# A change to a kernel

A Trainium2 kernel in raw Bass. Each change is traced through the code before it is run; then its result is given, and at the end why.

## The inputs

From the reference program:

~~~python
D_MODEL = 1024
BATCH = 1
SEQ = 4096
DEPTH = 1
N_MEM = 256
D_MIX = D_MODEL
D_GLA = D_MIX // 2
GLA_HEADS = 4
GLA_DK = (D_GLA // 2) // GLA_HEADS
GLA_DV = D_GLA // GLA_HEADS
GLA_RANK = 16
GLA_NORMALIZER = 16.0
CHUNK = 64
D_POOL = D_MIX // 4
POOL_WINDOWS = (2, 4, 8, 16)
POOL_GROUP = D_POOL // len(POOL_WINDOWS)
D_MEM = D_MIX - D_GLA - D_POOL
MEM_HEADS = 4
MEM_DH = D_MEM // MEM_HEADS
EPS = 1e-6
SPLIT_SIZES = (
    GLA_HEADS * GLA_DK,
    GLA_HEADS * GLA_DK,
    D_GLA,
    GLA_RANK,
    D_GLA,
    D_POOL,
    D_POOL,
    D_MEM,
    D_MEM,
)
D_IN = int(sum(SPLIT_SIZES))
SPLIT_IDX = [int(i) for i in np.cumsum(SPLIT_SIZES)[:-1]]
kernel_name = "hybrid_gla_pool_memxattn_block"
_drawn_inputs = setup_inputs
def setup_inputs(seed: int = 0) -> dict:
    key = jax.random.key(seed)
    ks = jax.random.split(key, 14)
    f = jnp.float32
    return {
        "x": jax.random.normal(ks[0], (BATCH, SEQ, D_MODEL), f),
        "mem": jax.random.normal(ks[1], (BATCH, N_MEM, D_MODEL), f),
        "norm_g": 1.0 + 0.02 * jax.random.normal(ks[2], (D_MODEL,), f),
        "w_in": jax.random.normal(ks[3], (D_MODEL, D_IN), f) * D_MODEL ** -0.5,
        "w_gk_up": jax.random.normal(ks[4], (GLA_RANK, GLA_HEADS * GLA_DK), f) * GLA_RANK ** -0.5,
        "b_gk": 0.01 * jax.random.normal(ks[5], (GLA_HEADS * GLA_DK,), f),
        "gla_norm_g": 1.0 + 0.02 * jax.random.normal(ks[6], (GLA_DV,), f),
        "pool_w": jax.random.normal(ks[7], (len(POOL_WINDOWS), POOL_GROUP, POOL_GROUP), f) * POOL_GROUP ** -0.5,
        "pool_scale": 1.0 + 0.02 * jax.random.normal(ks[8], (D_POOL,), f),
        "mem_norm_g": 1.0 + 0.02 * jax.random.normal(ks[9], (D_MODEL,), f),
        "w_mem_kv": jax.random.normal(ks[10], (D_MODEL, 2 * D_MEM), f) * D_MODEL ** -0.5,
        "w_out": jax.random.normal(ks[11], (D_MIX, D_MODEL), f) * D_MIX ** -0.5,
        "final_g": 1.0 + 0.02 * jax.random.normal(ks[12], (D_MODEL,), f),
    }
def setup_inputs(seed=0):
    import zlib
    import numpy as np
    out = dict(_drawn_inputs(seed))
    spreads = {}
    factors = {'norm_g': 3.26,
     'b_gk': 52.401,
     'gla_norm_g': 194.51,
     'pool_scale': 110.64,
     'mem_norm_g': 63.144,
     'final_g': 24.219}
    for name, (base, spread) in spreads.items():
        noise = np.random.default_rng([zlib.crc32(name.encode()), seed]).standard_normal(out[name].shape)
        drawn = base * np.exp(spread * noise) if base else spread * noise
        out[name] = __import__('jax').numpy.asarray(drawn.astype(out[name].dtype))
    for name, factor in factors.items():
        out[name] = (out[name] * factor).astype(out[name].dtype)
    return out
~~~

## The kernel

This version passes the check below. Parts that the changes do not touch are left out, as marked.

~~~python
from contextlib import ExitStack
import numpy as np
import concourse.bass as bass
from concourse import mybir
ALU = mybir.AluOpType
ACT = mybir.ActivationFunctionType
AX = mybir.AxisListType
F32 = mybir.dt.float32
F16 = mybir.dt.float16
I32 = mybir.dt.int32
BF16 = mybir.dt.bfloat16
P = 128
D = 1024
KT = D // P
TB = 256
NT = TB // P
CHUNK = 64
# ... lines 18 to 20 left out
DV = 128
RANK = 16
NPAIR = HEADS // 2
NMEM = 256
MT = NMEM // P
HALO = 16
EPS = 1e-6
# ... lines 28 to 40 left out
EXP_LN = "natural_log_exp_and_others"
O_X, O_XS, O_MIX, O_T, O_U, O_QB = 0, 8192, 24576, 32768, 41216, 43392
O_KD, O_KE, O_V, O_GATE, O_MHL = 47488, 49536, 51584, 55680, 63872
O_KAB, O_ST, O_S, O_Y, O_QM, O_SG, O_TP, O_END = 72064, 76160, 80256, 85376, 89472, 91520, 95616, 103808
QK, GV, UM, GG, PM = range(5)
# ... lines 46 to 49 left out
WO_SLOT = ((7, 0, 1, 2), (6, 3, 4, 5))
# ... lines 51 to 76 left out
def x_base(n):
    if isinstance(n, int) and n <= WHOLE:
        return 2 * n
    return XPARTS * n - 4 * WHOLE
# ... lines 81 to 86 left out
def hybrid_block(nc, xt, x, memt, w_qk, w_v, w_qm, w_g, w_p, w_ut, w_gk_up, vecs, pool_w, counts, w_mem, w_out,
                 final_g, out):
    NB = xt.shape[0]
    ctx = ExitStack()
    with ctx:
        def sb(name, shape, dt):
            return ctx.enter_context(nc.sbuf_tensor(name, shape, dt))
        def sem(name):
            return ctx.enter_context(nc.semaphore(name))
# ... lines 96 to 105 left out
        fg = sb("fg", [P, D], F32)
# ... lines 107 to 111 left out
        eps = sb("eps", [P, 2], F32)
        sca = sb("sca", [P, 88], F32)
# ... lines 114 to 117 left out
        rsum = sb("rsum", [P, 8], F32)
        wmx = sb("wmx", [P, KT], F32)
        small = sb("small", [P, 16], F32)
# ... lines 121 to 126 stand in the diff
            ap = arena[:, off // 4:(off + size) // 4]
            if dt != F32:
                ap = ap.bitcast(dt)
            if len(shape) == 2:
                ap = ap.rearrange("p (a b) -> p a b", b=shape[1])
            if len(shape) == 3:
                ap = ap.rearrange("p (a b c) -> p a b c", b=shape[1], c=shape[2])
            if len(shape) == 4:
                ap = ap.rearrange("p (a b c d) -> p a b c d", b=shape[1], c=shape[2], d=shape[3])
            return ap
        gg_d = nc.dram_tensor("gate_parts", (P, NPROD + 1, 2048), F16).ap()
        pm_d = nc.dram_tensor("side_parts", (P, NPROD + 1, 2048), F16).ap()
        fold_d = nc.dram_tensor("fold_parts", (P, KT, 256), F32).ap()
        wo_d = nc.dram_tensor("out_parts", (P, 2, 4, 2, 2, 512), F16).ap()
        xb = view(O_X, [KT, TB], F32)
        xs = view(O_XS, [2, 2, 4, 512], F16)
        mixed = view(O_MIX, [KT, TB], F32)
        sq = view(O_MIX, [KT, TB], F32)
        ta = view(O_T, [2, TB], F32)
        tm = view(O_T + 2048, [2, TB], F32)
        tb = view(O_T + 4096, [2, TB], F32)
        te = view(O_T + 6144, [2, TB], F32)
        lrs = view(O_KE, [TB], F32)
# ... lines 150 to 155 stand in the diff
        qb = view(O_QB, [NPAIR, 2, TB], F32)
        kd = view(O_KD, [NPAIR, TB], F32)
        ke = view(O_KE, [NPAIR, TB], F32)
        osq = [view(o, [2, TB], F32) for o in (O_KD, O_KE)]
        v = view(O_V, [NT, 512], F32)
        gate = view(O_GATE, [KT, TB], F32)
        mhl = view(O_MHL, [2, KT, TB], F16)
        pt = view(O_XS + 8192, [NPAIR, 8, TB], F16)
        ket = view(O_KAB, [NT, HEADS, DK], F32)
        sT = view(O_ST, [NT, 2 * NPAIR, P], F32)
        S = view(O_S, [NC + 1, NPAIR, P], F32)
        yb = view(O_Y, [D], F32)
# ... lines 168 to 208 left out
        wo = [[ring[:, s, :].rearrange("p (r k c) -> p r k c", r=2, k=2) for s in half] for half in WO_SLOT]
# ... lines 210 to 240 left out
        bank = [ctx.enter_context(nc.psum_tensor(f"bank{i}", [P, 512], F32)) for i in range(8)]
# ... lines 242 to 249 left out
        def col(n):
            return sca[:, n:n + 1]
        sw, iw, sc_in = sca[:, 0:5], sca[:, 8:13], sca[:, 16:21]
        s_o, i_o, s_m, i_m, sc_q, sc_out, e_tmp, m_tmp = (col(n) for n in range(24, 32))
        s_vk, i_vk, e_vk, m_vk = (sca[:, n:n + 2] for n in (32, 34, 36, 38))
        s_v, s_k, i_v, i_k = (col(n) for n in (32, 33, 34, 35))
        sc_ms, sc_neg, s_g, i_g, e_g, m_g, sc_x, g_top = (col(n) for n in range(40, 48))
        gx = sca[:, 48:56]
        e_w, m_w, w_top, qm_s = sca[:, 56:61], sca[:, 64:69], sca[:, 72:82], sca[:, 82:83]
        all_w = [bank[b][:, g:g + 1] for g, b in ((QK, 7), (GV, 7), (UM, 5), (GG, 2), (PM, 5))]
        all_g, all_vk, all_o = bank[5][:, 7:8], bank[2][:, 8:10], bank[7][:, 16:24]
        scale = {QK: (sc_q, sc_in[:, QK:QK + 1]), UM: (sc_in[:, UM:UM + 1], qm_s),
                 GG: (sc_in[:, GG:GG + 1], sc_in[:, GG:GG + 1]), PM: (sc_in[:, PM:PM + 1], sc_in[:, PM:PM + 1])}
        c_out = {QK: (qtmp, kd), UM: (ub[:, :, HALO:], qtmp), GG: (gate[:, 0:2, :], gate[:, 2:4, :]),
                 PM: (gate[:, 4:6, :], gate[:, 6:8, :])}
        d_vec, d_late, d_up, d_mem, d_wut, d_x, d_res, d_store = (
            sem(n) for n in ("d_vec", "d_late", "d_up", "d_mem", "d_wut", "d_x", "d_res", "d_store"))
        d_slot = [sem(f"d_slot{s}") for s in range(SLOTS)]
        d_kept, d_fold, d_fg, d_new, d_new0, d_raw = (
            sem(n) for n in ("d_kept", "d_fold", "d_fg", "d_new", "d_new0", "d_raw"))
        d_tile = [sem(f"d_tile{n}") for n in range(STAGES + 1)]
        d_wot = [sem(f"d_wot{n}") for n in range(4)]
        d_wqk, d_wv, d_wqm, d_wg, d_wp = (sem(n) for n in ("d_wqk", "d_wv", "d_wqm", "d_wg", "d_wp"))
        built, ident_ok, zeroed, kept, mem_sq, mem_sum, mem_ms, mem_rs, mem_n = (
            sem(n) for n in ("built", "ident_ok", "zeroed", "kept", "mem_sq", "mem_sum", "mem_ms", "mem_rs",
                             "mem_n"))
        mem_kv, fold_done, fold_out = (sem(n) for n in ("mem_kv", "fold_done", "fold_out"))
        max_in, w_sq, w_tot, tops, o_sq2 = (sem(n) for n in ("max_in", "w_sq", "w_tot", "tops", "o_sq2"))
        g_ready, w_scaled, kv_scaled, o_scaled = (sem(n) for n in ("g_ready", "w_scaled", "kv_scaled", "o_scaled"))
# ... lines 279 to 281 left out
        pe_f = {QK: sem("pe_qk"), UM: sem("pe_um"), GG: sem("pe_gg"), PM: sem("pe_pm")}
        cp = {QK: sem("cp_qk"), UM: sem("cp_um"), GG: sem("cp_gg"), PM: sem("cp_pm")}
        ad = {QK: sem("ad_qk"), UM: sem("ad_um"), GG: sem("ad_gg"), PM: sem("ad_pm")}
        qm_hi, qm_lo = (sem(n) for n in ("qm_hi", "qm_lo"))
        pe_lr, pe_logit, pe_v, pe_out, pe_ket, pe_sc, pe_ms, pe_st, pe_rb = (
            sem(n) for n in ("pe_lr", "pe_logit", "pe_v", "pe_out", "pe_ket", "pe_sc", "pe_ms", "pe_st", "pe_rb"))
        pe_pt, pe_o, pe_msq, pe_pv = (sem(n) for n in ("pe_pt", "pe_o", "pe_msq", "pe_pv"))
        lr_out, sp_ok, ex_ok, v_out, gate_out, y_nm, x_sq = (
            sem(n) for n in ("lr_out", "sp_ok", "ex_ok", "v_out", "gate_out", "y_nm", "x_sq"))
        ket_out, p_exp, p_hi, rb_st, x_hi, o_sq, o_st, m_hi = (
            sem(n) for n in ("ket_out", "p_exp", "p_hi", "rb_st", "x_hi", "o_sq", "o_st", "m_hi"))
        z_ok, gk_ok, b_ok, bl_ok, q_ok, dec_ok, kd_ok, ke_ok, pooled, y_add, y_ok = (
            sem(n) for n in ("z_ok", "gk_ok", "b_ok", "bl_ok", "q_ok", "dec_ok", "kd_ok", "ke_ok", "pooled",
                             "y_add", "y_ok"))
        sT_ok, max_ok, nmax_ok, rs_ok, s_ok, pt_out, xn_ok, og_ok, mix_g, mix_m, mix_p, mmax_ok, m_lo = (
            sem(n) for n in ("sT_ok", "max_ok", "nmax_ok", "rs_ok", "s_ok", "pt_out", "xn_ok", "og_ok",
                             "mix_g", "mix_m", "mix_p", "mmax_ok", "m_lo"))
# ... lines 299 to 304 stand in the diff
            step(1, False, True, False)
            step(2, False, False, False)
            step(3, False, False, False)
            with eng.Fori(WHOLE, NB - 1) as i:
                step(i, False, False, False)
            step(NB - 1, False, False, True)
            tail(NB)
        def is_whole(i):
            return isinstance(i, int) and i < WHOLE
        def makes_gates(i):
            return isinstance(i, int) and i == WHOLE - 2
        def makes_queries(i):
            return isinstance(i, int) and i == WHOLE - 1
# ... lines 318 to 326 left out
        def _(sp):
# ... lines 328 to 368 left out
            def tile_out(k):
                sp.wait_ge(lo_o, k + 1)
                sp.dma_start(wo_d[:, :, k // 2, :, k % 2, :], wot[k % 4]).then_inc(d_wot[k % 4], 16)
# ... lines 372 to 384 left out
            def residual(j, t):
                if isinstance(j, int) and j == 0 and t == 0:
                    sp.wait_ge(lo_o, KT)
                else:
                    sp.wait_ge(d_store, (j * NT + t) * 16)
                sp.dma_start(yb, x[bass.ds(j * TB + t * P, P), :]).then_inc(d_res, 16)
            def store(j, t):
                sp.wait_ge(y_ok, j * NT + t + 1)
                sp.dma_start(out[bass.ds(j * TB + t * P, P), :], yb).then_inc(d_store, 16)
            def step(i, first, second, last):
                if not last:
                    sp.wait_ge(x_hi, x_base(i + 1))
# ... lines 397 to 402 stand in the diff
                    sp.wait_ge(lo_wv, 2)
                    sp.wait_ge(lo_c, LATER[QK] + 4)
# ... lines 405 to 414 left out
                    for n in range(2 * STAGES, KT):
                        tile_in(n)
                    for k in range(4):
                        tile_again(k)
                    return
# ... lines 420 to 428 stand in the diff
                    if makes_gates(i):
                        for n in range(8):
# ... lines 431 to 434 left out
                    residual(i - 1, 0)
# ... lines 436 to 457 left out
                store(i - 1, 0)
                residual(i - 1, 1)
                if second or makes_gates(i):
                    sp.wait_ge(pe_out, 4 * i - 1)
                    whole_in(GG, gg_d, (0, 1, 2))
                    whole_in(PM, pm_d, (3,))
                    sp.wait_ge(pe_out, 4 * i)
                    whole_in(GG, gg_d, (3,))
                    whole_in(PM, pm_d, (0, 1, 2))
                elif not last:
                    sp.wait_ge(pe_out, 4 * i - 1)
                    gates_in((0, 1, 2))
                    sides_in((0,))
                    sp.wait_ge(pe_out, 4 * i)
# ... lines 472 to 481 stand in the diff
            def rms_sum(n):
                pe.wait_ge(sq_add, 3 * (n + 1))
                nc.tensor.matmul(bank[3][:, 0:TB], ones[:, :], sq[:, 0, :], start=True, stop=True).then_inc(pe_rb, 1)
            def total(g):
                pe.wait_ge(w_sq, 2 * (g + 1))
                nc.tensor.matmul(all_w[g], ones[:, :], w_top[:, 2 * g:2 * g + 1], start=True, stop=False)
                nc.tensor.matmul(all_w[g], ones[:, :], w_top[:, 2 * g + 1:2 * g + 2], start=False,
# ... lines 489 to 492 left out
            def memory_kv():
                pe.wait_ge(d_mem, 32)
                pe.wait_ge(mem_n, KT)
                for j in range(2):
                    for k in range(KT):
                        mm = nc.tensor.matmul(bank[6][:, j * NMEM:(j + 1) * NMEM], wmraw[:, k, j * P:(j + 1) * P],
# ... lines 499 to 502 left out
                for j in range(MT):
                    for k in range(KT):
                        mm = nc.tensor.matmul(bank[7][:, j * 256:(j + 1) * 256], memb[:, k, j * P:(j + 1) * P],
                                              wmraw[:, k, 256:512], start=k == 0, stop=k == KT - 1)
                mm.then_inc(mem_kv, 1)
            def fold_pool():
                pe.wait_ge(d_wut, 16)
                pe.wait_ge(d_up, 32)
                for n in range(KT // 2):
                    if n >= 2:
                        pe.wait_ge(fold_out, n - 1)
                    for k in (2 * n, 2 * n + 1):
                        for g in range(2):
                            mm = nc.tensor.matmul(bank[4 + 2 * (n % 2)][:, (k % 2) * 256 + g * P:(k % 2) * 256 + g * P + P],
# ... lines 517 to 523 left out
            def split(ap, tiles, parts):
                last = (tiles - 1, 2)
                for k in range(tiles):
                    for n, (a, b) in enumerate(((0, 0), (0, 1), (1, 0))):
                        lhs, rhs = parts(k, a, b)
                        mm = nc.tensor.matmul(ap, lhs, rhs, start=k == 0 and n == 0, stop=(k, n) == last)
# ... lines 530 to 576 left out
            def out_proj(j, n, arrived=None):
                t, h = n // 2, n % 2
                if n == 0:
                    pe.wait_ge(m_hi, j + 1)
                    pe.wait_ge(m_lo, j + 1)
                if n >= 2:
                    pe.wait_ge(y_add, 4 * j + n + 3)
                if arrived is not None and t == 0:
                    for s in WO_SLOT[h]:
                        pe.wait_ge(d_slot[s], 16 * loads("out", arrived, s))
                split(bank[h][:, :], KT, lambda k, p, r: (mhl[:, p, k, t * P:(t + 1) * P],
                                                          wo[h][k // 2][:, r, k % 2, :])).then_inc(pe_out, 1)
# ... lines 589 to 591 left out
            def bank_free(i, first, b):
                if first:
                    return
                pe.wait_ge(y_add, 4 * i - 1 + b)
            def step(i, first, second, last):
# ... lines 597 to 818 left out
                for p in range(NPAIR):
                    for m in range(MT):
                        for n, (a, b) in enumerate(((0, 0), (0, 1), (1, 0))):
                            for h in range(2):
                                c = (2 * p + h) * 64
                                mm = nc.tensor.matmul(bank[2][64 * h:64 * h + 64, p * TB:(p + 1) * TB],
                                                      vm[:, a, m, c:c + 64], pt[:, p, (h * MT + m) * 2 + b, :],
                                                      start=m == 0 and n == 0, stop=m == MT - 1 and n == 2)
                mm.then_inc(pe_pv, 1)
                if last:
# ... lines 829 to 831 left out
                else:
                    quarter(3)
                    head_ms(0)
# ... lines 835 to 844 stand in the diff
        @block.scalar
        def _(act):
# ... lines 847 to 849 left out
            nc.scalar.preload_act_table_set(EXP_LN)
            act.wait_ge(built, 3)
            def mem_squares():
                act.wait_ge(d_mem, 32)
                act.wait_ge(xn_ok, 2)
                nc.scalar.activation(msq, memb, ACT.Square).then_inc(mem_sq, 1)
            def mem_rstd():
                act.wait_ge(mem_ms, 1)
                nc.scalar.activation(rmem, bank[2][:, 0:NMEM], ACT.Ln, bias=eps[:, 0:1],
                                     scale=1.0 / D).then_inc(mem_rs, 1)
                act.wait_ge(mem_rs, 1)
                nc.scalar.activation(rmem, rmem, ACT.Exp, scale=-0.5).then_inc(mem_rs, 1)
            def sum_squares(g, count):
# ... lines 863 to 866 left out
                for h in range(2):
                    if h:
                        act.wait_ge(w_sq, 2 * g + 1)
                    nc.scalar.activation(shade[g], ap[h], ACT.Square,
                                         accum_out=w_top[:, 2 * g + h:2 * g + h + 1]).then_inc(w_sq, 1)
# ... lines 872 to 895 left out
            def weights_hi(g, chunks):
                act.wait_ge(w_scaled, g + 1)
                for c in chunks:
                    nc.scalar.activation(whole_parts[g][c][:, 0, :, :], block_of(g, c // 2, c % 2), ACT.Copy,
                                         scale=sw[:, g:g + 1]).then_inc(hi_c, 1)
# ... lines 901 to 918 left out
            def values_hi():
                act.wait_ge(kv_scaled, 1)
                nc.scalar.activation(vm[:, 0, :, :], vraw, ACT.Copy, scale=s_v).then_inc(hi_vk, 1)
                for h in range(2):
                    r = slice(64 * h, 64 * h + 64)
                    for half in range(2):
                        nc.scalar.activation(kst[64 * half:64 * half + 64, :, h, 0, :], kraw[r, :, :], ACT.Copy,
                                             scale=s_k[r, :]).then_inc(hi_vk, 1)
# ... lines 927 to 932 left out
            def tile_square(k):
                act.wait_ge(d_tile[k % STAGES], 16 * (k // STAGES + 1))
                if k:
                    act.wait_ge(o_sq2, k)
                nc.scalar.activation(shadow, stage[k % STAGES], ACT.Square, scale=o_gain[:, k:k + 1],
                                     accum_out=wmx[:, k:k + 1]).then_inc(o_sq2, 1)
# ... lines 939 to 947 left out
            def early_copies(i, g):
                act.wait_ge(pe_f[g], 3 * i + 1)
                nc.scalar.activation(tp[LANE[g]][0], region3(g, "a"), ACT.Copy, scale=scale[g][0]).then_inc(cp[g], 1)
                nc.scalar.activation(tp[LANE[g]][1], region3(g, "b"), ACT.Copy, scale=scale[g][1]).then_inc(cp[g], 1)
            def second_copy(i, g):
                act.wait_ge(pe_f[g], 3 * i + 2)
                nc.scalar.activation(tp[LANE[g]][2], region3(g, "a"), ACT.Copy, scale=scale[g][0]).then_inc(cp[g], 1)
            def third_copy(i, g):
                act.wait_ge(pe_f[g], 3 * i + 3)
                nc.scalar.activation(tp[LANE[g]][0], region3(g, "a"), ACT.Copy, scale=scale[g][1]).then_inc(cp[g], 1)
# ... lines 958 to 962 left out
            nc.scalar.activation(wlr[:, :, 0:RANK], rqk[:, :, 512:], ACT.Copy, scale=sw[:, QK:QK + 1]).then_inc(hi_lr, 1)
            weights_hi(QK, range(4))
# ... lines 965 to 972 stand in the diff
            def norm_y(j, t):
                act.wait_ge(y_add, 4 * (j + 1) + 2 * t + 2)
                act.wait_ge(pe_ms, 4 * (j + 1))
                nc.scalar.activation(junk, yb, ACT.Square, accum_out=ysum[:, 0:1]).then_inc(y_nm, 1)
                act.wait_ge(y_nm, 6 * j + 3 * t + 1)
                nc.scalar.activation(yr[:, 1:2], ysum[:, 0:1], ACT.Ln, bias=eps[:, 0:1],
                                     scale=1.0 / D).then_inc(y_nm, 1)
                act.wait_ge(y_nm, 6 * j + 3 * t + 2)
                nc.scalar.activation(yr[:, 0:1], yr[:, 1:2], ACT.Exp, scale=-0.5).then_inc(y_nm, 1)
            def step(i, first, second, last):
# ... lines 983 to 985 left out
                nc.scalar.activation(lrs[:, :], bank[3][:, 0:TB], ACT.Copy,
                                     scale=sc_in[:, QK:QK + 1]).then_inc(lr_out, 1)
                if not first and not second:
# ... lines 989 to 1029 left out
                def silu(n, g):
                    act.wait_ge(ad[g], 4 * (i + 1))
                    nc.scalar.activation(gate[:, 4 * n:4 * n + 4, :], gate[:, 4 * n:4 * n + 4, :],
                                         ACT.Silu).then_inc(gate_out, 1)
# ... lines 1034 to 1040 left out
                def v_copy(t):
# ... lines 1042 to 1046 left out
                    nc.scalar.activation(v[:, t, :], bank[t][:, :], ACT.Copy,
                                         scale=sc_in[:, GV:GV + 1]).then_inc(v_out, 1)
# ... lines 1049 to 1070 left out
                elif is_whole(i):
                    if second:
                        for k in range(4):
                            out_hi(k)
                    if makes_gates(i):
                        made_hi(3)
                        mixed_hi(i - 1)
                    if makes_queries(i):
                        made_hi(11)
                        mixed_hi(i - 1)
                    act.wait_ge(mix_m, i)
                    first_row(i, GG)
# ... lines 1083 to 1090 stand in the diff
                    act.wait_ge(m_lo, i)
                    squares(i + 1)
                    if makes_gates(i):
# ... lines 1094 to 1096 left out
                    act.wait_ge(mix_p, i)
# ... lines 1098 to 1100 left out
                    qm_split()
                    if makes_queries(i):
                        made_hi(12)
# ... lines 1104 to 1109 stand in the diff
                    silu(0, GG)
                    silu(1, PM)
                    nc.scalar.preload_act_table_set(EXP_LN)
                    v_copy(0)
                    v_copy(1)
                else:
# ... lines 1116 to 1121 left out
                    mixed_hi(i - 1)
                    if not last:
                        act.wait_ge(m_lo, i)
# ... lines 1125 to 1151 left out
                def p_exp_of(n):
                    act.wait_ge(max_ok, 4 * i + n + 1)
                    nc.scalar.activation(nm[:, 2 * n:2 * n + 2], mx[:, 2 * n:2 * n + 2], ACT.Copy,
                                         scale=sc_neg).then_inc(nmax_ok, 1)
# ... lines 1156 to 1162 left out
                    for h in range(2):
                        a = nc.scalar.activation(pr[n % 2][:, h, :], bank[2 + n % 2][:, h * 256:(h + 1) * 256], ACT.Exp,
                                                 bias=nm[:, 2 * n + h:2 * n + h + 1], scale=sc_ms,
                                                 accum_out=psum_p[:, 2 * n + h:2 * n + h + 1])
                    a.then_inc(p_exp, 1)
                def p_hi_of(n):
# ... lines 1169 to 1171 left out
                    for h in range(2):
                        a = nc.scalar.activation(phl[n % 2][:, 0, h, :], pr[n % 2][:, h, :], ACT.Copy,
                                                 scale=rsum[:, 2 * n + h:2 * n + h + 1])
                    a.then_inc(p_hi, 1)
                def raw_gate(n):
                    if first:
# ... lines 1178 to 1181 left out
                        nc.scalar.activation(whole_out[g][n % 2], row_of(0, g, n % 2), ACT.Copy,
                                             scale=scale[g][n % 2]).then_inc(cp[g] if n % 2 == 0 else ad[g], 4)
# ... lines 1184 to 1191 left out
                if first:
                    weights_hi(PM, (2, 3))
                elif not last:
# ... lines 1195 to 1220 stand in the diff
                for p in range(NPAIR):
                    act.wait_ge(pe_msq, 2 * i + p + 1)
                    nc.scalar.activation(osq[p], bank[6 + p][:, :].rearrange("p (a t) -> p a t", a=2), ACT.Ln,
# ... lines 1224 to 1242 stand in the diff
            nc.vector.memset(keep[:, :], 1.0).then_inc(kept, 1)
            dve.wait_ge(kept, 1)
            nc.vector.memset(keep[:, 0:TB:CHUNK], 0.0).then_inc(kept, 1)
# ... lines 1246 to 1250 left out
            def exponents(src, s, inv, m_tmp=m_tmp, e_tmp=e_tmp):
                after(nc.vector.tensor_scalar(m_tmp, src, TINY, None, ALU.max))
                after(nc.vector.tensor_scalar(e_tmp.bitcast(I32), m_tmp.bitcast(I32), EXP_MASK, None, ALU.bitwise_and))
                nc.vector.tensor_scalar(s.bitcast(I32), e_tmp.bitcast(I32), -1.0, SCALE_FIELD, ALU.mult, ALU.add)
                after(nc.vector.tensor_scalar(inv.bitcast(I32), e_tmp.bitcast(I32), INV_FIELD, None, ALU.add))
# ... lines 1256 to 1308 left out
            def fold_rows(n0, signal):
                for n, half in enumerate((4, 2, 1)):
                    if n:
                        dve.wait_ge(signal, n0 + n)
                    nc.vector.tensor_tensor(sq[:, 0:half, :], sq[:, 0:half, :], sq[:, half:2 * half, :],
                                            ALU.add).then_inc(signal, 1)
            def normalise(n):
                dve.wait_ge(rb_st, 2 * n + 2)
                for k in range(KT):
                    a = nc.vector.scalar_tensor_tensor(xb[:, k, :], xb[:, k, :], gx[:, k:k + 1], sq[:, 1, :],
                                                       ALU.mult, ALU.mult)
                    if k % (KT // 2) == KT // 2 - 1:
                        a.then_inc(xn_ok, 1)
            dve.wait_ge(d_vec, 16)
            nc.vector.tensor_reduce(g_top, g_in, AX.X, ALU.max, apply_absolute_value=True).then_inc(tops, 1)
# ... lines 1324 to 1328 left out
            dve.wait_ge(x_sq, 1)
            fold_rows(0, sq_add)
            normalise(0)
            weights_scale(QK)
            dve.wait_ge(hi_lr, 1)
            nc.vector.scalar_tensor_tensor(wlr[:, :, RANK:], rqk[:, :, 512:], sw[:, QK:QK + 1], wlr[:, :, 0:RANK],
                                           ALU.mult, ALU.subtract).then_inc(lo_lr, 1)
            nc.vector.tensor_scalar(sc_q, sc_in[:, QK:QK + 1], QSCALE, None, ALU.mult).then_inc(g_ready, 1)
            nc.vector.memset(qm_s, 2.0 ** -QBITS).then_inc(g_ready, 1)
            weights_lo(QK, range(4))
            def mixed_scale(n):
                dve.wait_ge(m_all, n + 1)
                nc.vector.tensor_scalar(m_tmp, bank[6][:, 0:1], TINY, None, ALU.max).then_inc(m_st, 1)
                dve.wait_ge(m_st, 4 * n + 1)
                nc.vector.tensor_scalar(e_tmp.bitcast(I32), m_tmp.bitcast(I32), EXP_MASK, None,
                                        ALU.bitwise_and).then_inc(m_st, 1)
                dve.wait_ge(m_st, 4 * n + 2)
                nc.vector.tensor_scalar(i_m.bitcast(I32), e_tmp.bitcast(I32), INV_FIELD, None,
                                        ALU.add).then_inc(m_st, 1)
                nc.vector.tensor_scalar(s_m.bitcast(I32), e_tmp.bitcast(I32), -1.0, SCALE_FIELD, ALU.mult,
                                        ALU.add).then_inc(m_st, 1)
# ... lines 1350 to 1357 stand in the diff
            def add_rows(j, n):
                t, h = n // 2, n % 2
                if h == 0:
                    dve.wait_ge(d_res, 16 * (NT * j + t + 1))
                dve.wait_ge(sc_ok, j + 1)
                dve.wait_ge(pe_out, 4 * j + n + 1)
                c = slice(h * 512, (h + 1) * 512)
                nc.vector.scalar_tensor_tensor(yb[:, c], bank[h][:, :], sc_out, yb[:, c], ALU.mult,
                                               ALU.add).then_inc(y_add, 1)
            def norm_rows(j, t):
                if isinstance(j, int) and j == 0 and t == 0:
                    dve.wait_ge(d_fg, 16)
                dve.wait_ge(y_add, 4 * (j + 1) + 2 * t + 2)
                dve.wait_ge(y_nm, 6 * j + 3 * t + 3)
                nc.vector.scalar_tensor_tensor(yb, yb, yr[:, 0:1], fg[:, :], ALU.mult, ALU.mult).then_inc(y_ok, 1)
            for n in range(4):
                nc.vector.memset(nm[:, n:n + 1], 0.0).then_inc(y_add, 1)
            def step(i, first, second, last):
# ... lines 1376 to 1457 left out
                if first:
# ... lines 1459 to 1465 left out
                    nc.vector.tensor_reduce(kvmax[:, 1:2], kraw, AX.XY, ALU.max,
                                            apply_absolute_value=True).then_inc(tops, 1)
                    normalise(1)
                    dve.wait_ge(mem_kv, 2)
                    nc.vector.tensor_reduce(kvmax[:, 0:1], vraw, AX.XY, ALU.max,
                                            apply_absolute_value=True).then_inc(tops, 1)
# ... lines 1472 to 1481 left out
                    nc.vector.scalar_tensor_tensor(vm[:, 1, :, :], vraw, s_v, vm[:, 0, :, :], ALU.mult,
                                                   ALU.subtract).then_inc(lo_vk, 1)
                    second_row(i, UM)
                    dve.wait_ge(hi_vk, 5)
                    for h in range(2):
                        r = slice(64 * h, 64 * h + 64)
                        for half in range(2):
                            nc.vector.scalar_tensor_tensor(kst[64 * half:64 * half + 64, :, h, 1, :], kraw[r, :, :],
                                                           s_k[r, :], kst[r, :, h, 0, :], ALU.mult,
                                                           ALU.subtract).then_inc(lo_vk, 1)
                elif is_whole(i):
                    second_row(i, GG)
                    if second:
                        for k in range(4, KT):
                            out_lo(k)
                        mixed_lo(i - 1)
                    if makes_gates(i):
# ... lines 1499 to 1504 stand in the diff
                    if makes_queries(i):
                        made_lo(12)
# ... lines 1507 to 1511 left out
                else:
                    add_2(i, GG)
                    mixed_scale(i - 1)
                    dve.wait_ge(halo_ok, i + 1)
                    add_11(i, UM)
                    mixed_lo(i - 1)
# ... lines 1518 to 1607 left out
                def rows(n):
                    if not first:
                        add_rows(i - 1, n)
# ... lines 1611 to 1636 left out
                rows(1)
# ... lines 1638 to 1640 left out
                pt_copy(2, 6)
                if not first:
                    norm_rows(i - 1, 0)
# ... lines 1644 to 1650 stand in the diff
                dve.wait_ge(gate_out, 2 * (i + 1))
                dve.wait_ge(pooled, 4 * (i + 1))
                nc.vector.tensor_tensor(mixed[:, 4:6, :], ub[:, :, HALO:], gate[:, 4:6, :], ALU.mult).then_inc(mix_p, 1)
# ... lines 1654 to 1660 stand in the diff
                    head(1, 4)
# ... lines 1662 to 1680 stand in the diff
            nc.gpsimd.memset(ones[:, :], 1.0).then_inc(built, 1)
            nc.gpsimd.memset(eps[:, 0:1], EPS)
            nc.gpsimd.memset(eps[:, 1:2], 0.0)
# ... lines 1684 to 1693 left out
            def fold_rows(n0):
                for n, half in enumerate((4, 2, 1)):
                    if n:
                        pool.wait_ge(sq_add, n0 + n)
                    nc.gpsimd.tensor_tensor(sq[:, 0:half, :], sq[:, 0:half, :], sq[:, half:2 * half, :],
                                            ALU.add).then_inc(sq_add, 1)
# ... lines 1700 to 1752 left out
            def windows(i):
# ... lines 1754 to 1761 left out
                nc.gpsimd.tensor_tensor(s2[:, :, 1:L], ub[:, :, 1:L], ub[:, :, 0:L - 1], ALU.add).then_inc(w_sum, 1)
                pool.wait_ge(w_sum, 4 * i + 1)
                nc.gpsimd.tensor_tensor(s4[:, :, 3:L], s2[:, :, 3:L], s2[:, :, 1:L - 2], ALU.add).then_inc(w_sum, 1)
                nc.gpsimd.tensor_copy(ub[:, :, 0:HALO], ub[:, :, TB:TB + HALO]).then_inc(halo_ok, 1)
                pool.wait_ge(w_sum, 4 * i + 2)
                nc.gpsimd.tensor_tensor(s2[:, 1, 7:L], s4[:, 1, 7:L], s4[:, 1, 3:L - 4], ALU.add).then_inc(w_sum, 1)
                pool.wait_ge(w_sum, 4 * i + 3)
                nc.gpsimd.tensor_tensor(s4[:, 1, 15:L], s2[:, 1, 15:L], s2[:, 1, 7:L - 8], ALU.add).then_inc(w_sum, 1)
            def step(i, first, second, last):
# ... lines 1771 to 1774 left out
                if makes_queries(i):
                    pool.wait_ge(d_raw, 64)
                    combine(QK, range(4))
# ... lines 1778 to 1784 stand in the diff
                    pool.wait_ge(d_raw, 128)
                    combine(UM, range(4))
                windows(i)
                if not last:
# ... lines 1789 to 1791 left out
                    nc.gpsimd.tensor_tensor(idle[:, 2:3], eps[:, 0:1], eps[:, 1:2], ALU.add)
# ... lines 1793 to 1843 left out
~~~

## The check

Each version is built for the chip and then run in the instruction-level simulator with its race detector on. The run must end, and the outputs must be finite and agree with the reference within bounds. A version can fail by a data race, a semaphore race, a deadlock, NaN or inf, wrong values, a read of memory that it has not written, or a refusal by the build. The simulator fills memory that was never written with NaN and refuses most reads of bytes that still belong to an earlier tile. The race detector takes semaphore waits and drains, with what follows from them, as order. Queue order serves between TensorE's matmuls and transposes, except in the row-tile case below; on another engine it does not order a compute instruction's write after an earlier compute instruction's read, whatever the distance. It also counts as data races, when nothing orders them, two engines on one PSUM bank and 32-partition quadrant, reads included; two matmuls from different row tiles of one tiling mode into one bank and quadrant; and two Pool instructions in which different Q7 cores both read or both write the same 16 partitions, the cores being counted from each operand's start partition. A wait on an engine's compute instruction covers its earlier compute instructions. Most reads of SBUF or PSUM bytes last written under another tensor's name are refused, padding included.

## Change 1, to the kernel above

~~~diff
--- before.py
+++ after.py
@@ -121,6 +121,7 @@
         ysum, yr, mmax = small[:, 0:2], small[:, 2:4], small[:, 4:8]
         kvmax = small[:, 8:12]
         idle = small[:, 12:15]
+        last_sum, last_bias, last_root = small[:, 8:10], small[:, 10:11], small[:, 11:12]
         g_in, g_mem, b_gk, o_gain = vec[:, 0:8], vec[:, 8:16], vec[:, 16:18], vec[:, 18:26]
         def view(off, shape, dt):
             size = int(np.prod(shape)) * (2 if dt in (F16, BF16) else 4)
@@ -150,6 +151,7 @@
         s2 = view(O_T, [2, HALO + TB], F32)
         s4 = view(O_T + 2176, [2, HALO + TB], F32)
         junk = view(O_QM, [D], BF16)
+        yt = [view(O_X + 4096 * t, [D], F32) for t in range(NT)]
         pr = [view(O_T + 2048 * b, [2, NMEM], F32) for b in range(2)]
         phl = [view(O_T + 4096 + 2048 * b, [2, 2, NMEM], F16) for b in range(2)]
         ub = view(O_U, [2, HALO + TB], F32)
@@ -299,6 +301,8 @@
         w_sum, halo_ok, sq_add, p_lo, x_lo, m_all, s_carry, sg_ok = (
             sem(n) for n in ("w_sum", "halo_ok", "sq_add", "p_lo", "x_lo", "m_all", "s_carry", "sg_ok"))
         m_st, sc_ok, cut_ok = (sem(n) for n in ("m_st", "sc_ok", "cut_ok"))
+        d_tail = [sem(f"d_tail{t}") for t in range(NT)]
+        half_max, y_gain, y_end = (sem(n) for n in ("half_max", "y_gain", "y_end"))
         block = ctx.enter_context(nc.Block())
         def run_blocks(eng, step, tail):
             step(0, True, False, False)
@@ -397,6 +401,10 @@
                     sp.wait_ge(x_lo, x_base(i + 1))
                     sp.dma_start(xb, xt[i + 1] if isinstance(i, int) else xt[bass.ds(i + 1, 1)].rearrange(
                         "a p k t -> (a p) k t")).then_inc(d_x, 16)
+                else:
+                    sp.wait_ge(x_lo, x_base(NB))
+                    for t in range(NT):
+                        sp.dma_start(yt[t], x[(NB - 1) * TB + t * P:(NB - 1) * TB + (t + 1) * P, :]).then_inc(d_tail[t], 16)
                 if first:
                     sp.wait_ge(fold_out, 4)
                     sp.dma_start(fold_d, rum[:, :, 0:256]).then_inc(d_fold, 16)
@@ -420,9 +428,9 @@
                 if is_whole(i):
                     if second:
                         for k in range(KT):
-                            tile_out(k)
                             if k < 4:
                                 tile_again(k + 4)
+                            tile_out(k)
                         for n in range(4):
                             sp.wait_ge(d_wot[n], 32)
                         sp.wait_ge(d_kept, 128)
@@ -472,10 +480,12 @@
                     gates_in((3, 4, 5, 6))
                 store(i - 1, 1)
             def tail(n):
-                for t in range(NT):
-                    residual(n - 1, t)
-                    store(n - 1, t)
-                sp.wait_ge(d_store, 16 * NT * n)
+                r = (n - 1) * TB
+                sp.wait_ge(y_end, 1)
+                sp.dma_start(out[r:r + P, :], yt[0]).then_inc(d_store, 16)
+                sp.wait_ge(y_end, 2)
+                sp.dma_start(out[r + P:r + TB, 512:], yt[1][:, 512:]).then_inc(d_store, 16)
+                sp.wait_ge(d_store, 16 * (NT * n + 1))
             run_blocks(sp, step, tail)
         @block.tensor
         def _(pe):
@@ -835,10 +845,17 @@
                     head_ms(1)
             def tail(n):
                 mix_sum(n - 1)
-                for b in range(4):
-                    if b < 2:
-                        bank_free(n, False, b)
-                    out_proj(n - 1, b)
+                for q, b in enumerate((4, 5, 2, 3)):
+                    t, h = q // 2, q % 2
+                    for k in range(KT):
+                        if q == 0 and k % 2 == 0:
+                            pe.wait_ge(m_hi, n + k // 2)
+                            pe.wait_ge(m_lo, n + k // 2)
+                        for j, (p, r) in enumerate(((0, 0), (0, 1), (1, 0))):
+                            mm = nc.tensor.matmul(bank[b][:, :], mhl[:, p, k, t * P:(t + 1) * P],
+                                                  wo[h][k // 2][:, r, k % 2, :], start=k == 0 and j == 0,
+                                                  stop=k == KT - 1 and j == 2)
+                    mm.then_inc(pe_out, 1)
             for i in range(NB):
                 step(i, i == 0, i == 1, i == NB - 1)
             tail(NB)
@@ -965,8 +982,6 @@
             sum_squares(GV, 16)
             def mixed_hi(n):
                 act.wait_ge(m_st, 4 * n + 4)
-                if isinstance(n, int) and n == NB - 1:
-                    act.wait_ge(pe_out, 4 * n)
                 if isinstance(n, int) and n == 0:
                     act.wait_ge(lo_o, KT)
                 nc.scalar.activation(mhl[:, 0, :, :], mixed, ACT.Copy, scale=s_m).then_inc(m_hi, 1)
@@ -1083,8 +1098,6 @@
                     if second:
                         for k in range(4, KT):
                             out_hi(k)
-                        act.wait_ge(d_wot[3], 32)
-                        act.dma_start(fg[:, :], final_g.partition_broadcast(P)).then_inc(d_fg, 16)
                         mixed_hi(i - 1)
                     if makes_gates(i):
                         made_hi(4)
@@ -1104,6 +1117,9 @@
                         made_hi(13)
                         made_hi(14)
                     first_row(i, PM)
+                    if second:
+                        act.wait_ge(d_wot[3], 32)
+                        act.dma_start(fg[:, :], final_g.partition_broadcast(P)).then_inc(d_fg, 16)
                     if makes_queries(i):
                         made_hi(15)
                     rstd(i + 1)
@@ -1195,26 +1211,28 @@
                     x_plain(i + 1)
                 p_exp_of(2)
                 p_exp_of(3)
+                if first:
+                    tile_square(3)
                 p_hi_of(2)
                 p_hi_of(3)
                 if first:
-                    act.wait_ge(cp[GG], 4)
-                    silu(0, GG)
-                    nc.scalar.preload_act_table_set(EXP_LN)
+                    tile_square(4)
+                    tile_square(5)
                 if not first:
                     norm_y(i - 1, 0)
                 raw_gate(2)
                 raw_gate(3)
                 if first:
                     x_plain(1)
-                    tile_square(3)
-                    tile_square(4)
                 for p, b in ((0, 5), (1, 4)):
                     act.wait_ge(pe_o, 2 * i + p + 1)
                     nc.scalar.activation(osq[p], bank[b][:, :].rearrange("p (a t) -> p a t", a=2),
                                          ACT.Square).then_inc(o_sq, 1)
-                if first:
-                    tile_square(5)
+                    if first:
+                        act.wait_ge(cp[GG if p == 0 else PM], 4)
+                        silu(p, GG if p == 0 else PM)
+                if first:
+                    nc.scalar.preload_act_table_set(EXP_LN)
                 if not last and not is_whole(i + 1):
                     x_mixed(i + 1, SG3)
                     x_mixed(i + 1, SG1)
@@ -1224,19 +1242,40 @@
                                          bias=eps[:, 0:1], scale=1.0 / DV).then_inc(o_st, 1)
                     act.wait_ge(o_st, 4 * i + 2 * p + 1)
                     nc.scalar.activation(osq[p], osq[p], ACT.Exp, scale=-0.5).then_inc(o_st, 1)
-                if first:
-                    act.wait_ge(cp[PM], 4)
-                    silu(1, PM)
-                    nc.scalar.preload_act_table_set(EXP_LN)
                 if not last and not is_whole(i + 1):
                     x_mixed(i + 1, SG2)
                     x_mixed(i + 1, SG4)
-                if last:
-                    norm_y(i - 1, 1)
             def tail(n):
-                mixed_hi(n - 1)
-                norm_y(n - 1, 0)
-                norm_y(n - 1, 1)
+                act.wait_ge(m_st, 4 * n)
+                act.wait_ge(pe_out, 4 * (n - 1))
+                for k in range(0, KT, 2):
+                    nc.scalar.activation(mhl[:, 0, k:k + 2, :], mixed[:, k:k + 2, :], ACT.Copy, scale=s_m).then_inc(m_hi, 1)
+                norm_y(n - 2, 1)
+                added, norms = 4 * n, 6 * (n - 1)
+                act.wait_ge(y_add, added + 2)
+                nc.scalar.activation(junk, yt[0], ACT.Square, accum_out=ysum[:, 0:1]).then_inc(y_nm, 1)
+                act.wait_ge(y_nm, norms + 1)
+                nc.scalar.activation(yr[:, 1:2], ysum[:, 0:1], ACT.Ln, bias=eps[:, 0:1], scale=1.0 / D).then_inc(y_nm, 1)
+                act.wait_ge(y_nm, norms + 2)
+                nc.scalar.activation(yr[:, 0:1], yr[:, 1:2], ACT.Exp, scale=-0.5).then_inc(y_nm, 1)
+                act.wait_ge(y_add, added + 3)
+                act.wait_ge(y_nm, norms + 3)
+                nc.scalar.activation(junk[:, 0:512], yt[1][:, 0:512], ACT.Square,
+                                     accum_out=last_sum[:, 0:1]).then_inc(y_nm, 1)
+                act.wait_ge(y_add, added + 4)
+                nc.scalar.activation(junk[:, 512:], yt[1][:, 512:], ACT.Square,
+                                     accum_out=last_sum[:, 1:2]).then_inc(y_nm, 1)
+                act.wait_ge(y_nm, norms + 5)
+                act.wait_ge(y_gain, 1)
+                nc.scalar.activation(last_root, last_sum[:, 1:2], ACT.Ln, bias=last_bias, scale=1.0 / D).then_inc(y_nm, 1)
+                act.wait_ge(y_nm, norms + 6)
+                nc.scalar.activation(last_root, last_root, ACT.Exp, scale=-0.5).then_inc(y_nm, 1)
+                act.wait_ge(y_nm, norms + 7)
+                act.wait_ge(y_gain, 2)
+                nc.scalar.activation(yt[1][:, 0:512], yt[1][:, 0:512], ACT.Copy, scale=last_root).then_inc(y_nm, 1)
+                act.wait_ge(y_nm, norms + 8)
+                r = (n - 1) * TB + P
+                act.dma_start(out[r:r + P, 0:512], yt[1][:, 0:512]).then_inc(d_store, 16)
             run_blocks(act, step, tail)
         @block.vector
         def _(dve):
@@ -1350,8 +1389,6 @@
                 dve.wait_ge(m_st, 4 * n + 3)
                 nc.vector.tensor_scalar(sc_out, i_m, i_o, None, ALU.mult).then_inc(sc_ok, 1)
             def mixed_lo(n):
-                if isinstance(n, int) and n == NB - 1:
-                    norm_rows(n - 1, 1)
                 dve.wait_ge(m_hi, n + 1)
                 nc.vector.scalar_tensor_tensor(mhl[:, 1, :, :], mixed, s_m, mhl[:, 0, :, :], ALU.mult,
                                                ALU.subtract).then_inc(m_lo, 1)
@@ -1499,6 +1536,9 @@
                         made_lo(4)
                         made_lo(5)
                         made_lo(6)
+                    if second:
+                        dve.wait_ge(x_sq, 3)
+                        fold_rows(6, sq_add)
                     second_row(i, UM)
                     if makes_gates(i):
                         made_lo(7)
@@ -1644,7 +1684,8 @@
                 pt_copy(3, 7)
                 if not last:
                     dve.wait_ge(xn_ok, 2 * (i + 2))
-                rows(2)
+                if not last:
+                    rows(2)
                 if first:
                     head(0, 5)
                     head(1, 4)
@@ -1654,7 +1695,12 @@
                 dve.wait_ge(pe_pv, i + 1)
                 nc.vector.scalar_tensor_tensor(mixed[:, 6:8, :], bank[2][:, :].rearrange("p (a t) -> p a t", a=2), i_v,
                                                gate[:, 6:8, :], ALU.mult, ALU.mult).then_inc(mix_m, 1)
-                if not last:
+                if last:
+                    dve.wait_ge(mix_p, i + 1)
+                    dve.wait_ge(mix_m, i + 1)
+                    nc.vector.tensor_reduce(mmax[:, 2:3], mixed[:, 4:8, :], AX.XY, ALU.max,
+                                            apply_absolute_value=True).then_inc(half_max, 1)
+                else:
                     rows(3)
                 if not first:
                     head(0, 5)
@@ -1662,19 +1708,47 @@
                 dve.wait_ge(mix_p, i + 1)
                 dve.wait_ge(mix_m, i + 1)
                 dve.wait_ge(mix_g, 2 * (i + 1))
-                nc.vector.tensor_reduce(mmax[:, 1:2], mixed, AX.XY, ALU.max,
-                                        apply_absolute_value=True).then_inc(mmax_ok, 1)
                 if last:
-                    rows(3)
-                elif not first:
-                    norm_rows(i - 1, 1)
+                    nc.vector.tensor_reduce(mmax[:, 3:4], mixed[:, 0:4, :], AX.XY, ALU.max,
+                                            apply_absolute_value=True).then_inc(half_max, 1)
+                    dve.wait_ge(half_max, 2)
+                    nc.vector.tensor_tensor(mmax[:, 1:2], mmax[:, 2:3], mmax[:, 3:4], ALU.max).then_inc(mmax_ok, 1)
+                    rows(2)
+                else:
+                    nc.vector.tensor_reduce(mmax[:, 1:2], mixed, AX.XY, ALU.max,
+                                            apply_absolute_value=True).then_inc(mmax_ok, 1)
+                    if not first:
+                        norm_rows(i - 1, 1)
             def tail(n):
                 mixed_scale(n - 1)
-                mixed_lo(n - 1)
-                for t in range(NT):
-                    add_rows(n - 1, 2 * t)
-                    add_rows(n - 1, 2 * t + 1)
-                    norm_rows(n - 1, t)
+                for k in range(0, KT, 2):
+                    dve.wait_ge(m_hi, n + k // 2)
+                    nc.vector.scalar_tensor_tensor(mhl[:, 1, k:k + 2, :], mixed[:, k:k + 2, :], s_m, mhl[:, 0, k:k + 2, :],
+                                                   ALU.mult, ALU.subtract).then_inc(m_lo, 1)
+                add_rows(n - 2, 3)
+                norm_rows(n - 2, 1)
+                dve.wait_ge(sc_ok, n)
+                added, norms = 4 * n, 6 * (n - 1)
+                for q, b in enumerate((4, 5, 2, 3)):
+                    t, c = q // 2, slice(512 * (q % 2), 512 * (q % 2) + 512)
+                    if q % 2 == 0:
+                        dve.wait_ge(d_tail[t], 16)
+                    dve.wait_ge(pe_out, 4 * (n - 1) + q + 1)
+                    nc.vector.scalar_tensor_tensor(yt[t][:, c], bank[b][:, :], sc_out, yt[t][:, c], ALU.mult,
+                                                   ALU.add).then_inc(y_add, 1)
+                    if q == 1:
+                        dve.wait_ge(y_add, added + 2)
+                        dve.wait_ge(y_nm, norms + 3)
+                        nc.vector.scalar_tensor_tensor(yt[0], yt[0], yr[:, 0:1], fg[:, :], ALU.mult,
+                                                       ALU.mult).then_inc(y_end, 1)
+                    if q == 2:
+                        dve.wait_ge(y_nm, norms + 4)
+                        nc.vector.tensor_scalar(last_bias, last_sum[:, 0:1], 1.0 / D, EPS, ALU.mult, ALU.add).then_inc(y_gain, 1)
+                        nc.vector.tensor_tensor(yt[1][:, 0:512], yt[1][:, 0:512], fg[:, 0:512], ALU.mult).then_inc(y_gain, 1)
+                dve.wait_ge(y_add, added + 4)
+                dve.wait_ge(y_nm, norms + 7)
+                nc.vector.scalar_tensor_tensor(yt[1][:, 512:], yt[1][:, 512:], last_root, fg[:, 512:], ALU.mult,
+                                               ALU.mult).then_inc(y_end, 1)
             run_blocks(dve, step, tail)
         @block.gpsimd
         def _(pool):
@@ -1778,7 +1852,7 @@
                 if first:
                     pool.wait_ge(x_sq, 2)
                     fold_rows(3)
-                elif not last:
+                elif not second and not last:
                     pool.wait_ge(x_sq, i + 2)
                     fold_rows(3 * (i + 1))
                 if makes_queries(i):
~~~

### Trace

1. Hunks in order.
 - Names: `last_sum`, `last_bias`, `last_root` on `small` columns 8..11; `yt[t]` at `O_X + 4096*t`; semaphores `d_tail`, `half_max`, `y_gain`, `y_end`.
 - SP: the last step loads `yt` after `x_lo`; `tile_again(k + 4)` goes before `tile_out(k)`; the tail stores from `yt`.
 - PE tail: banks 4, 5, 2, 3, with `m_hi`/`m_lo` waited per pair of k.
 - ACT: `mixed_hi` loses a `pe_out` wait; the `fg` load, `tile_square` and `silu` move; the tail is rewritten.
 - DVE: `mixed_lo` loses `norm_rows(n - 1, 1)`; block 2's `fold_rows` comes from Pool; the last step's `rows(2)` moves after the max and `rows(3)` goes into the tail; the max is split; the tail is rewritten.
 - Pool: `fold_rows` is skipped for `second`.

2. `yt` over `xb`. `xb` is 8*256*4 = 8192 bytes and `yt` is 2*4096, so the ranges match inside the same arena. Could ACT still be reading `xb`? The last step waits only `x_lo >= x_base(NB)`, while other steps also wait `x_hi`. Each low part is the residue of its high part, so the low work should follow the high. The lines that make them are left out; nothing printed shows a fault.

3. SP `tile_again(k + 4)` before `tile_out(k)`. `tile_out(k)` waits `lo_o >= k + 1`. The body of `tile_again` is left out; reuse of its stage would need about the same count. No printed line closes a cycle.

4. `fold_rows(6, sq_add)` on DVE at i = 1. Pool would have run `x_sq >= 3` and `fold_rows(3*2 = 6)`, so the counts match: later rounds wait 7 and 8. `sq` aliases `mixed`, which `mixed_lo(0)` reads just before on DVE. ACT runs `act.wait_ge(m_lo, i)` with i = 1 before `squares(2)`, and DVE waits `x_sq` 3, so that read is ordered before the writes. No cycle: ACT needs `m_lo` 1, which DVE issues earlier.

5. ACT moves in step 0. `silu(0, GG)` and `silu(1, PM)` keep their order, and their `cp`/`ad` increments come from `raw_gate`, issued earlier. `gate_out` now rises after the `pe_o` waits and before `o_st`. DVE waits `gate_out` 2 later. `fg` is still loaded behind `d_wot[3] >= 32`, and its reader waits `d_fg`.

6. PE tail. `m_hi` stands at n-1 before the tail and four chunks bring n..n+3; the waits for k = 0, 2, 4, 6 are n, n+1, n+2, n+3. Are banks 4, 5, 2, 3 free? DVE's heads (5, 4) and its `mix_m` read (2) precede `mixed_scale`, whose `m_st` ACT awaits before its first `m_hi`; ACT's own PSUM reads precede `m_hi` as well. `mhl` is rewritten after `act.wait_ge(pe_out, 4 * (n - 1))`, which covers all of block n-2's matmuls. Closed.

7. Progress. `out_proj(n-2, 3)` waits `y_add` 4(n-2)+6 = 4n-2, which `rows(1)` reaches (4 memsets + 4(n-2) + 2). It does not need `rows(2)` or `rows(3)`, so `pe_out` reaches 4(n-1). ACT issues its `m_hi` chunks before `norm_y(n-2, 1)`, which needs `y_add` 4n from DVE's `add_rows(n-2, 3)`. No deadlock.

8. Tail counters. `y_nm` is 6(n-1) after `norm_y(n-2, 1)`; then square 1, Ln 2, Exp 3, half square 4, half square 5, Ln 6, Exp 7, Copy 8. Every wait matches. In-place `yt[1]` times `fg` on DVE follows `y_nm` norms+4, which followed `y_add` added+3, so DVE's own add is ordered too. `d_store`: 2(n-1) earlier stores plus three give 2n+1, equal to `NT * n + 1`. The mean square is sum1/D plus `last_bias` = sum0/D + EPS, which is right.

9. Split max. `mmax[:, 2:3]` and `mmax[:, 3:4]` are written before `half_max` 2 and combined into `mmax[:, 1:2]`; `mix_sum` follows `mmax_ok`. The operands are legal.

10. Order of the scale in the DVE tail. The sequence is `mixed_scale(n - 1)`, four low chunks, `add_rows(n - 2, 3)`, `norm_rows(n - 2, 1)`, then `dve.wait_ge(sc_ok, n)`. `mixed_scale` ends with `nc.vector.tensor_scalar(sc_out, i_m, i_o, ...).then_inc(sc_ok, 1)`, raising `sc_ok` to n. `add_rows(n-2, 3)` reads `sc_out` but waits only `sc_ok >= j + 1` = n-1, met one block before. In the old code `rows(3)` of that block ran before `mixed_scale(n - 1)`.

11. Does another wait order that write and read? The low chunks wait `m_hi` n..n+3; ACT's `m_hi` follows `m_st >= 4n`, the `s_m` instruction, which is issued before `sc_out`'s. `pe_out` 4(n-2)+4 belongs to old matmuls. With n = 3 there is no `d_res` wait, as h = 1. So no wait between them includes the `sc_out` write. The Trainium skill's Vector page says a same-engine read after write is not made safe by the drain and wants a semaphore, though it measured one intervening instruction as enough on silicon; here four stand between.

12. Values for the same place. The addition for rows of block n-2, t = 1, columns 512..1023 should use block n-2's inverse scale but gets block n-1's. Both are powers of two taken from a block's sum of the partitions' maxima, so they agree when the sums share an exponent, which adjacent blocks often do. A value error is therefore possible but not certain.

13. The reverse hazard: `rows(2)` reads `sc_out` before `mixed_scale` writes it. The `m_st` waits inside `mixed_scale` are on DVE instructions issued after `rows(2)`, and so cover it. Only the later read stands open.

14. Weighing: buffers, counts and banks of the new tail close. The open place is `sc_out`, written by `mixed_scale(n - 1)` and read by `add_rows(n - 2, 3)` with no wait between on any schedule; wrong values from the same misplacement depend on data. The forecast is a data race on `sc_out`.

Verdict before the run: it fails with a data race (chance of passing: 27 in 100).

### Result

The version failed with a data race.

~~~text
RaceCondition: Single-core race (core 0)
READ(sca) without proper synchronization with prior op WRITE(sca) which is DVE instruction #1574, but this READ is only synchronized with DVE instructions through #1573.
Prior Instruction I-18581 : DVE TensorScalarPtr wait:S[m_st]>=63 out=[dt.float32@sca_set+29:[[88, 128], [1, 1]]] in=[dt.float32@sca_set+27:[[88, 128], [1, 1]], dt.float32@sca_set+25:[[88, 128], [1, 1]]] op0=AluOpType.mult reverse0=False op1=AluOpType.bypass reverse1=False apply_transpose=False is_tensor_scalar_addr=False is_scalar_tensor_tensor=False is_tensor_tensor_scan=False negate_second_output=False  update:S[sc_ok]++1
Current Instruction I-18592 : DVE TensorScalarPtr wait:S[pe_out]>=60 out=[dt.float32@arena_set+21856:[[25952, 128], [1, 512]]] in=[dt.float32@bank1_set:[[512, 128], [1, 512]], dt.float32@sca_set+29:[[88, 128], [1, 1]], dt.float32@arena_set+21856:[[25952, 128], [1, 512]]] op0=AluOpType.mult reverse0=False op1=AluOpType.add reverse1=False apply_transpose=False is_tensor_scalar_addr=False is_scalar_tensor_tensor=True is_tensor_tensor_scan=False negate_second_output=False  update:S[y_add]++1
~~~

## Trying a fix

Steps 10 and 11 found this. The WRITE is DVE #1574, `sca` column 29 (`sc_out`), with `m_st` 63; the READ is the `bank1` addition at `pe_out` 60, `add_rows(14, 3)`. It must read before `mixed_scale(15)` writes, because step 12's scale is wrong even after a wait.

~~~diff
--- before.py
+++ after.py
@@ -1721,4 +1721,5 @@
                         norm_rows(i - 1, 1)
             def tail(n):
+                add_rows(n - 2, 3)
                 mixed_scale(n - 1)
                 for k in range(0, KT, 2):
@@ -1726,5 +1727,4 @@
                     nc.vector.scalar_tensor_tensor(mhl[:, 1, k:k + 2, :], mixed[:, k:k + 2, :], s_m, mhl[:, 0, k:k + 2, :],
                                                    ALU.mult, ALU.subtract).then_inc(m_lo, 1)
-                add_rows(n - 2, 3)
                 norm_rows(n - 2, 1)
                 dve.wait_ge(sc_ok, n)
~~~

The addition now reads block n-2's `sc_out`, already covered by `sc_ok` n-1, and the waits on `m_st` inside `mixed_scale` order the overwrite after it. `pe_out` 60 needs only `y_add` 62, reached by `rows(1)`, so no cycle appears; the kernel before the change had this order as well. `y_add` totals stay. The remaining risk is a later fault in the rewritten tail that the first race hid; its printed counters close. Chance of passing: 88 in 100.

The patched version passed the check.

The pass confirms that the moved addition cures the race. That the addition also takes block 14's scale follows from the order of the code, since the failing run stopped at the race and showed no values. The patched version was not run on a chip. "It must read before `mixed_scale(15)` writes" is too strong: block 15's inverse scale in a column of its own would also do. The move gives up part of the change: `mixed_scale(15)` now queues behind the wait for `pe_out` 60 and behind the addition. The low chunks needed `pe_out` 60 already, because ACT waits for it before the `m_hi` that they await.

## Why change 1 failed

The deciding rule comes from the check and the message: outside TensorE, queue order is not counted, so the read needs a wait that covers the write, or an explicit drain between them. ACT's `m_hi` brings DVE order up to the `s_m` instruction, issued just before the `sc_out` one, and no further. Before the change, `rows(3)` ran inside the last step, ahead of the tail's `mixed_scale`.

On a chip the stale read is unlikely: the Vector page found one intervening op enough and four stand here. In program order block 14's rows still take block 15's scale, wrong whenever the two differ (not run).

The trace in hindsight. The forecast of the trace was right. Step 10 decided it, and step 11 supplied the exact gap. Recounted: `y_add` 4n - 2 for `out_proj(n-2, 3)`, `d_store` 2n + 1, `y_nm` to norms + 8, and four low chunks between write and read in the failing version all hold. Steps 2 and 3 rested on left-out lines, and step 12's claim that exponents often agree was a guess. The result does not settle whether the values would have differed. In the patched version the addition reads before `sc_out` is rewritten, so neither the race nor step 12's wrong scale remains; its pass also closes the doubts of steps 2 and 3 for the checker.

To carry over. When a change moves a consumer past the code that recomputes its per-block scalar, ask which value the consumer wants. If it wants the new value, a wait or, on the same engine, an explicit drain must cover the recomputing write; if it wants the older one, it must read before that write, or one of the two values needs a place of its own. A wait that reaches only the instruction issued before that write leaves the read unordered.
